# A change to a kernel

A Trainium2 kernel in raw Bass. Each change is traced through the code before it is run; then its result is given, and at the end why.

## The inputs

From the reference program:

~~~python
D_MODEL = 1024
BATCH = 1
SEQ = 256
DEPTH = 2
MEM_LEN = 256
Q_BLOCK = 128
RMS_EPS = 1e-6
SSM_WIDTH = D_MODEL // 2
SSM_GROUP = 16
SSM_GROUPS = SSM_WIDTH // SSM_GROUP
SSM_STATE = 64
SB_HEADS = 8
SB_HEAD_DIM = 64
SB_WIDTH = SB_HEADS * SB_HEAD_DIM
DA_HEADS = 4
DA_QK_DIM = 64
DA_V_DIM = 2 * DA_QK_DIM
DA_QK_WIDTH = DA_HEADS * 2 * DA_QK_DIM
DA_WIDTH = DA_HEADS * DA_V_DIM
ROT_DIM = DA_QK_DIM // 4
ROPE_THETA = 500000.0
N_BRANCH = 3
BRANCH_WIDTH = 512
XA_HEADS = 4
XA_HEAD_DIM = 128
XA_WIDTH = XA_HEADS * XA_HEAD_DIM
MLP_HIDDEN = 4 * D_MODEL
IN_SPLITS = (SSM_WIDTH, SB_WIDTH, SB_WIDTH, SB_WIDTH, DA_QK_WIDTH, DA_QK_WIDTH, DA_WIDTH, N_BRANCH * D_MODEL)
N_IN = sum(IN_SPLITS)
kernel_name = 'hybrid_s5_stickbreak_diffattn_gated'
~~~

The reference program's inputs, by name, type and shape:

~~~text
x: float32 [1, 256, 1024]
mem: float32 [1, 256, 1024]
positions: int32 [1, 256]
norm_mix: float32 [2, 1024]
w_in: float32 [2, 1024, 6656]
ssm_lam_re: float32 [2, 32, 64]
ssm_lam_im: float32 [2, 32, 64]
ssm_log_dt: float32 [2, 32]
ssm_b_re: float32 [2, 32, 64, 16]
ssm_b_im: float32 [2, 32, 64, 16]
ssm_c_re: float32 [2, 32, 16, 64]
ssm_c_im: float32 [2, 32, 16, 64]
ssm_d: float32 [2, 512]
ssm_w_glu: float32 [2, 512, 1024]
diff_lambda: float32 [2, 4, 64]
diff_subln: float32 [2, 128]
w_branch: float32 [2, 3, 512, 1024]
w_out: float32 [2, 1024, 1024]
norm_cross: float32 [2, 1024]
norm_mem: float32 [2, 1024]
w_xq: float32 [2, 1024, 512]
w_xkv: float32 [2, 1024, 1024]
w_xo: float32 [2, 512, 1024]
norm_mlp: float32 [2, 1024]
w_up: float32 [2, 1024, 4096]
w_down: float32 [2, 4096, 1024]
norm_final: float32 [1024]
~~~

## The kernel

This version passes the check below. Parts that the changes do not touch are left out, as marked.

~~~python
import math
from contextlib import ExitStack
import numpy as np
import concourse.bass as bass
from concourse import mybir
ALU = mybir.AluOpType
ACT = mybir.ActivationFunctionType
AX = mybir.AxisListType
F32 = mybir.dt.float32
F32R = mybir.dt.float32r
I32 = mybir.dt.int32
P = 128
DEPTH, D, T = 2, 1024, 256
NT = T // P
KD = D // P
BW = 512
KB = BW // P
HIDDEN = 4 * D
SB_PAIRS, HD = 4, 64
DA_HEADS = 4
XA_HEADS = 4
ROT, ROT_HALF = 16, 8
ROPE_THETA = 500000.0
RMS_EPS = 1e-6
GROUPS, GC, STATES = 32, 16, 64
STILES = GROUPS * STATES // P
BL = 4
NB = T // BL
PC = BL * GC
TAB_STEPS = 6
HALVES = [slice(0, PC), slice(PC, 2 * PC)]
X_PARTS = [slice(0, 2), slice(2, 4), slice(4, 8)]
BIG, NEG = 3.0e38, -1.0e30
TWO_PI = 2 * math.pi
PI_HI = float(np.float32(6.28125))
PI_MID = float(np.float32(TWO_PI - 6.28125))
PI_LO = float(np.float32(TWO_PI - 6.28125 - float(np.float32(TWO_PI - 6.28125))))
PI_SAFE = float(np.nextafter(np.float32(math.pi), np.float32(0)))
ROUND = 1.5 * 2.0 ** 23
CW = 1024
LO, HI = 7, 4
AHEAD = HI // 2
R_MIX, R_CROSS, R_MEM, R_MLP, R_D, R_SUBLN, R_LRE, R_LIM, R_DT, R_END = 0, 8, 16, 24, 32, 48, 49, 65, 96, 112
def plan():
    units, name = [], {}
    def add(key, *u):
        name[key] = len(units)
        units.append(u)
    def wide(key, mat, kind, c0, n=2):
        for i in range(n):
            if kind == "T":
                add((key, i), mat, "T", KD, 256, 0, c0 + 256 * i)
            else:
                add((key, i), mat, "N", 4, 512, 4 * (i % 2), c0 + 512 * (i // 2))
# ... lines 55 to 74 left out
    def up(g):
        for i in range(2):
            add(("up", g, i), "w_up", "T", KD, 256, 0, 512 * g + 256 * i)
    def down(g):
        for cb in range(2):
            add(("down", g, cb), "w_down", "N", 4, 512, 4 * g, 512 * cb)
    groups = HIDDEN // 512
    up(0)
    for g in range(1, groups):
        up(g)
        down(g - 1)
    down(groups - 1)
    return units, name
UNITS, AT_UNIT = plan()
NU = len(UNITS)
NC = 2 * NU
FIRST = [13, 12]
K_AT = [22, 25]
F_AT = [15, 18, 2 * (AT_UNIT["up", 0, 0] + 13) + 11, 2 * (AT_UNIT["up", 0, 0] + 13) + 14]
MIDWAY = []
def side_stages(l):
    side = {u: [] for u in range(-1, NU)}
    def after(u, *stage):
        side[u].append(stage)
    up0 = AT_UNIT["up", 0, 0]
    if l:
        after(-1, "turn_x", "mix", 0)
        after(-1, "mm_k", 1)
        after(-1, "turn_x", "mix", 1)
    after(-1, "norm", "mix")
    if l == 0:
# ... lines 106 to 109 left out
    for half in range(2):
# ... lines 111 to 118 left out
    def pre(tgt, u):
        after(u["ct"], "p_ct", tgt)
        for r in range(2):
            after(u["cv"][r], "p_cv", tgt, r)
        after(u["b0"], "p_b0", tgt)
        after(u["f"][0], "mm_f", tgt)
        after(u["f"][1], "p_f", tgt)
        for n in range(3):
            after(u["bt"][n], "p_bt", tgt, n)
        for at, k, part in u["ph"]:
            after(at, "p_ph", tgt, k, part)
# ... lines 130 to 197 left out
RANK = {"da_o": -1, "da_t": 1, "sb_p": 0, "da_p": 0, "sb_u": 1, "sb_s": 2, "da_s": 2, "da_c": 3, "da_n": 3,
        "ssm_in": 4, "ssm_out": 6}
SIDES = [side_stages(l) for l in range(DEPTH)]
ACT_PREP_EARLY = set(range(0, 16)) | set(range(AT_UNIT["up", 0, 0], NU))
DVE_PREP_EARLY = set(range(0, 6)) | set(range(AT_UNIT["up", 0, 0], NU))
ACT_EVAC_LAST = set(range(17, 23))
PREP_BEFORE_EVAC = set(range(AT_UNIT["up", 0, 0], NU))
# ... lines 205 to 222 left out
def opens(key):
    if key[0] in ("sv", "dq", "dk", "dv", "xv"):
        return key[1] == 0
    if key[0] == "wout":
        return key[1] % 2 == 0
    if key[0] == "down":
        return key[1] == 0
    return True
def closes(key):
    if key[0] in ("sv", "dq", "dk", "dv", "xv"):
        return key[1] == 1
    if key[0] == "wout":
        return key[1] % 2 == 1
    if key[0] == "down":
        return key[1] == HIDDEN // 512 - 1
    return True
TURN_BANKS = ["X0", "X1", "A2", "A3"]
# ... lines 240 to 254 left out
NORMS = ["mix", "cross", "mlp"]
NORM_SEQ = [(l, n) for l in range(DEPTH) for n in ("mix", "mem", "cross", "mlp") if n != "mem" or l == 0]
KEYS = [None] * NU
for _k, _i in AT_UNIT.items():
    KEYS[_i] = _k
BANKS = ["A0", "A1", "A2", "A3", "T0", "T1", "X0", "X1"]
USES = {b: [] for b in BANKS}
# ... lines 262 to 269 left out
OWN_SIGNAL = ("ssm_out", "sb_p", "da_p")
FULLS = {b: [k for k in USES[b] if not (k[1] in AT_UNIT or k[1] == ("down",) or k[1][0] in OWN_SIGNAL)] for b in BANKS}
class Signal:
    def __init__(self, ctx, nc, name, per_layer, credit=0, step=1, total=None):
        self.sem = ctx.enter_context(nc.semaphore(name))
        self.name, self.per_layer, self.credit, self.step, self.made = name, per_layer, credit, step, 0
        self.total = per_layer * DEPTH if total is None else total
    def value(self, layer, n):
        return layer * (self.per_layer * self.step) + (n * self.step + self.credit)
class Steps:
    def __init__(self, order, layer=None):
        self.order, self.n, self.last, self.layer = order, 0, None, layer
    def mid(self):
        self.n += 1
        self.last = (self.order, self.n)
        return self.order, 1
    def sig(self, signal, n=None):
        signal.made += 1
        n = signal.made - self.layer * signal.per_layer if n is None else n
        self.last = (signal.sem, signal.value(self.layer, n))
        return signal.sem, 1
    def mark(self, milestones):
        milestones.n += 1
        self.last = (milestones.order, milestones.n)
        return milestones.order, 1
    def at(self, signal, n):
        return signal.sem, signal.value(self.layer, n)
    def mine(self):
        return self.last
def hybrid_trunk(nc, a, out):
    with ExitStack() as ctx:
        def sb(name, shape, dt=F32):
            return ctx.enter_context(nc.sbuf_tensor("s_" + name, shape, dt))
        def sem(name):
            return ctx.enter_context(nc.semaphore(name))
        def signal(name, per_layer, credit=0, step=1, total=None):
            s = Signal(ctx, nc, name, per_layer, credit, step, total)
            signals.append(s)
            return s
        def counted(name, total, credit=0, step=1):
            return signal(name, 0, credit, step, total)
# ... lines 311 to 321 left out
        uB = sb("uB", [P, STILES, NB])
# ... lines 323 to 346 left out
        eps = sb("eps", [P, 2])
# ... lines 348 to 354 left out
        xn = gates[:, 0:8, :].rearrange("p (t k) n -> p t (k n)", t=NT)
# ... lines 356 to 368 left out
        uB_flat = uB[:, :, :].rearrange("p i n -> p (i n)")
# ... lines 370 to 376 left out
        def merged(cb):
            return (bT_hi[:, 0:4, :], bT_lo[:, 0:4, :]) if cb == 0 else (hT_hi[:, 4:8, :], hT_lo[:, 4:8, :])
        def macc(cb, j):
            return dv[:, j, :] if cb == 0 else st_y[:, 0, 512 * j:512 * j + 512]
# ... lines 381 to 383 left out
        bank = {b: ctx.enter_context(nc.psum_tensor("p_" + b, [P, 512], F32)) for b in BANKS}
# ... lines 385 to 391 left out
        half_rows = signal("half_rows", len(by_rows))
# ... lines 393 to 427 left out
        NJ = NT * DA_HEADS
# ... lines 429 to 435 left out
        mem_hi, mem_lo = signal("mem_hi", KD // 2), signal("mem_lo", KD // 2)
        xmax_ready, xw_ready = signal("xmax_ready", XA_HEADS), signal("xw_ready", XA_HEADS)
        xo_hi = signal("xo_hi", XA_HEADS)
        NUP = 2 * (HIDDEN // 512)
        up_copied = signal("up_copied", NUP)
        sq_made, hid_hi, hid_ready = signal("sq_made", NUP), signal("hid_hi", NUP), signal("hid_ready", NUP)
        act_order, dve_order, pool_order = sem("act_order"), sem("dve_order"), sem("pool_order")
        pos_landed = sem("pos_landed")
        sp_held = sem("sp_held")
        nf_landed, stored = sem("nf_landed"), sem("stored")
        consts_made, zeroed = sem("consts_made"), sem("zeroed")
        pre_act, pre_dve = sem("pre_act"), sem("pre_dve")
        end_act, end_dve = sem("end_act"), sem("end_dve")
        def full_at(l, b, stage):
            return full[b], FULLS[b].index((l, stage)) + 1
        def before(l, b, use):
            return free[b], USES[b].index((l, use))
        def freed(l, b, use):
            return free[b], USES[b].index((l, use)) + 1
        def chunk_src(g):
            l, c = divmod(g, NC)
            return a["weights"][l, c].rearrange("p (k n) -> p k n", k=UNITS[c // 2][2] // 2)
        def wslot(tile, u):
            return tile.rearrange("p (k n) -> p k n", k=UNITS[u][2] // 2)
        def f32(ap):
            return ap.bitcast(F32)
        gain_row = {"mix": R_MIX, "cross": R_CROSS, "mlp": R_MLP}
        SS, R0, VV, TT, RSTD = (stat[:, 2 * i:2 * i + 2] for i in range(5))
        SS1, SS0V, RMEM = stat[:, 36:38], stat[:, 38:40], stat[:, 64:66]
        dg = [ptmp[:, t * P:t * P + P] for t in range(NT)]
        DNB = [stat[:, 10 + 2 * i:12 + 2 * i] for i in range(2)]
        DMX = stat[:, 14:16]
        DRS = [stat[:, 16 + 2 * i:18 + 2 * i] for i in range(2)]
        DRR, DR2 = stat[:, 20:22], stat[:, 22:23]
        XRS = [stat[:, 24 + 2 * i:26 + 2 * i] for i in range(XA_HEADS)]
        XNB = [stat[:, 32 + 2 * i:34 + 2 * i] for i in range(XA_HEADS)]
        OSS, OR0, OVV, OTT, ORSTD = (stat[:, 40 + 4 * i:44 + 4 * i] for i in range(5))
        GSUB = stat[:, 60:61]
        XSCALE, DSCALE = float(P) ** -0.5, float(HD) ** -0.5
        DT, LD, DEC4, T1, T2 = (small[:, i, :] for i in range(5))
        RDEN, DECAY = DT, LD
        LB1, PART = small[:, 6:8, :], small[:, 8:12, :].rearrange("p (r n) i -> p r n i", r=2)
        TH, THR, COS, SIN = (small[:, i:i + 8, :] for i in (12, 20, 28, 36))
        THA, KK = TH, SIN
        TURN = small[:, 28:44, :].rearrange("p (r n) i -> p r n i", r=2)
        FACTORS = small[:, 44:60, :].rearrange("p (r n) i -> p r n i", r=2)
        RC, RS, RN, R2 = (stat[:, i:i + 2] for i in (66, 68, 70, 72))
        def norm_input(l, which, half, t):
            if which == "mem":
                return rows_landed, 1
            if which == "mix" and l == 0:
                return x_landed, 1
            if which == "mix":
                b = f"A{2 * half + t}"
                return free[b], sum(k[0] < l for k in USES[b])
            if which == "cross":
                return freed(l, f"A{2 * half + t}", ("wout", 2 * half))
            return freed(l, f"A{2 * (1 - half) + t}", ("xo", half))
        def angles(t):
            return 1 + TAB_STEPS + (t == 0)
        def by_place(ap):
            return ap.rearrange("p (k b j) -> p k j b", b=NB, j=BL)
        def by_tile(ap):
            return ap.rearrange("p (k n) -> p k n", n=T)
        def by_block(ap):
            return ap.rearrange("p (k j b) -> p k j b", b=NB, j=BL)
        def rows_done(u, t):
            return (chunk_done, 2 * u + 2) if t else (half_rows, by_rows.index(u) + 1)
        def x_part(t, key):
            cb = {"wout": lambda: key[1] // 2, "xo": lambda: key[1], "down": lambda: key[2]}[key[0]]()
            return x[:, t, 512 * cb:512 * cb + 512]
        def coming(l, u):
            if u < 0:
                return list(range(AHEAD)) if l == 0 else []
            n = l * NU + u + AHEAD
            return [n] if n < DEPTH * NU else []
        u_turn = nc.dram_tensor("u_turn", (DEPTH, BW, T), F32, kind="Internal").ap()
        k_turn = nc.dram_tensor("k_turn", (DEPTH, 2 * GC, STILES, PC), F32, kind="Internal").ap()
        f_turn = nc.dram_tensor("f_turn", (DEPTH, BL, 2, 2 * STILES, STATES), F32, kind="Internal").ap()
        y_turn = nc.dram_tensor("y_turn", (DEPTH, BW, T), F32, kind="Internal").ap()
        block = ctx.enter_context(nc.Block())
        @block.sync
        def _(sp):
            def load_chunk(g):
                if g >= LO:
                    sp.wait_ge(chunk_done.sem, g - LO + 1)
                sp.dma_start(wslot(raw[g % LO][:, :], g % NC // 2), chunk_src(g)).then_inc(raw_landed[g % LO], 16)
            def load(dst, src, landed):
                landed.made += 1
                sp.dma_start(dst, src).then_inc(landed.sem, 16)
            def load_params(t):
                load(col[:, :], a["col"][t], prm_landed)
            def load_matrices(t):
                load(dv[:, :, :], a["ssm_bc"][t], mat_landed)
            def load_b(t):
                load(bt[:, :, :, :], a["ssm_bt"][t], bt_landed)
            def turn_f(t, part, st):
                if part == 0:
                    sp.wait_ge(*st.at(*freed(0, "X0", ("mm_f", t))))
                    for r in range(2):
                        for h in range(2):
                            load(f_turn[t, :, h, STILES * r:STILES * r + STILES, :], fT[PC * r:PC * r + PC, PC * h:PC * h + PC],
                                 f_out)
                else:
                    sp.wait_ge(*st.at(f_out, 4 * (t + 1)))
                    for h in range(2):
                        for j in range(BL):
# ... lines 543 to 545 left out
            def spread_k(l, part, st):
                if part == 0:
                    use = ("mm_k", l)
                    sp.wait_ge(*st.at(*freed(l, stage_banks(use)[0], use)))
                    dst = k_turn[l].rearrange("p (m q) n -> q p m n", q=4)
                    for q in range(4):
                        load(dst[q], kst[32 * q:32 * q + 32, :, :], k_out)
                else:
                    sp.wait_ge(*st.at(k_out, 4))
                    for h in range(2):
                        for j in range(BL):
                            p = PC * h + GC * j
                            load(kt[p:p + GC, :, GC * j:PC], k_turn[l][GC * h:GC * h + GC, :, 0:PC - GC * j], k_in)
            def load_x_t(i):
                k = X_PARTS[i]
                load(x_t[:, k, :], a["x_t"][:, k, :], xt_landed[i])
            def turn_u(l, part, st):
                if part < 2:
                    sp.wait_ge(*st.at(*freed(l, ["A0", "A2"][part], ("u", part))))
                    load(u_turn[l].rearrange("(k p) n -> p k n", p=P)[:, 2 * part:2 * part + 2, :],
                         u_flat[:, 512 * part:512 * part + 512].rearrange("p (k n) -> p k n", n=T), u_out)
                else:
                    sp.wait_ge(*st.at(u_out, 2))
                    src = u_turn[l].rearrange("(i h c) (j b) -> h j c i b", h=2, c=GC, j=BL)
                    for h in range(2):
                        for j in range(BL):
                            p = PC * h + GC * j
                            load(uB[p:p + GC, :, :], src[h, j], u_in)
            def turn_y(l, part, st):
                if part == 0:
                    for i, b in enumerate(("A2", "A0")):
                        sp.wait_ge(*st.at(*freed(l, b, ("ssm_out", 2 * i))))
                    dst = y_turn[l].rearrange("(i h c) (j b) -> h j c i b", h=2, c=GC, j=BL)
                    for h in range(2):
                        for j in range(BL):
                            p = PC * h + GC * j
                            load(dst[h, j], y_flat[p:p + GC, :].rearrange("c (i b) -> c i b", b=NB), y_out)
                else:
                    sp.wait_ge(*st.at(y_out, 2 * BL))
                    load(gl, y_turn[l].rearrange("(k p) n -> p k n", p=P), y_in)
            for l in range(DEPTH):
                st = Steps(None, l)
                for c in range(NC):
# ... lines 589 to 602 left out
                    if l == 0 and c == 2 * AT_UNIT["up", 1, 0]:
                        sp.wait_ge(*st.at(prm_read, 1))
                        sp.wait_ge(*st.at(*freed(l, "A3", ("turn_x", "mlp", 1))))
                        load_params(1)
                    if l == 0 and c == 2 * AT_UNIT["up", 1, 1]:
# ... lines 608 to 615 left out
                        turn_u(l, (16, 17, 24).index(c), st)
                    if c in (2 * (FIRST[l] + 6) + 9, 2 * (FIRST[l] + 6) + 12):
                        turn_y(l, int(c == 2 * (FIRST[l] + 6) + 12), st)
                    if l == 0 and c == 2 * AT_UNIT[("gate", 0), 0]:
                        sp.wait_ge(*st.at(s_ready, KB))
                        load(mem_raw, a["mem"][0].rearrange("(t p) d -> p t d", p=P), rows_landed)
                        sp.wait_ge(*st.at(lam_made, 1))
                        load(mem_t[:, :, :], a["mem_t"], mem_landed)
            sp.wait_ge(chunk_done.sem, chunk_done.value(DEPTH - 1, 2 * AT_UNIT["up", 2, 0]))
            sp.dma_start(uB_flat, a["norm_final"].partition_broadcast(P))\
              .then_inc(nf_landed, 16)
            for t in range(NT):
                sp.wait_ge(end_dve, 7 + t)
                sp.dma_start(out[0].rearrange("(t p) d -> p t d", p=P)[:, t, :], xn[:, t, :]).then_inc(stored, 16)
            sp.wait_ge(stored, 16 * NT)
        @block.gpsimd
        def _(pool):
            for s in signals:
                if s.credit:
                    pool.sem_inc(s.sem, s.credit)
            nc.gpsimd.memset(kt[:, :, :], 0.0).then_inc(zeroed, 1)
            nc.gpsimd.memset(bN0[:, :, :, :], 0.0).then_inc(zeroed, 1)
            cst = Steps(consts_made)
            nc.gpsimd.memset(ident[:, :], 0.0).then_inc(*cst.mid())
            nc.gpsimd.memset(tri[:, :], 1.0).then_inc(*cst.mid())
# ... lines 641 to 656 left out
            def tt(o, i0, i1, op=ALU.mult):
                return nc.gpsimd.tensor_tensor(o, i0, i1, op)
# ... lines 659 to 665 left out
                def pair(m):
                    return m.unsqueeze(1).broadcast_to([P, 2, STILES])
# ... lines 668 to 680 left out
                def product(o, f, g):
                    tt(o, f, g[:, 0:1, :, :].broadcast_to([P, 2, 2, STILES])).then_inc(*st.mid())
                    tt(PART, f, g[:, 1:2, :, :].broadcast_to([P, 2, 2, STILES])).then_inc(*st.mid())
                    pool.wait_ge(*st.mine())
                    tt(o[:, 0], o[:, 0], PART[:, 1], ALU.subtract).then_inc(*st.mid())
                    ins = tt(o[:, 1], o[:, 1], PART[:, 0], ALU.add)
                    return ins
                def factor(i, n=1, step=1):
                    return FACTORS[:, :, i:i + step * (n - 1) + 1:step, :]
# ... lines 690 to 745 left out
        def _(act):
            def fn(o, i, f=ACT.Copy, **kw):
                return nc.scalar.activation(o, i, f, **kw)
            act.dma_start(x_t[:, X_PARTS[0], :], a["x_t"][:, X_PARTS[0], :]).then_inc(xt_landed[0].sem, 16)
            act.dma_start(col[:, :], a["col"][0]).then_inc(prm_landed.sem, 16)
            act.dma_start(stat[:, 62:64].bitcast(I32), a["positions"]).then_inc(pos_landed, 16)
            xt_landed[0].made += 1
            prm_landed.made += 1
            act.wait_ge(pre_dve, 1)
            for l in range(DEPTH):
# ... lines 756 to 758 left out
                def prep_chunk(g):
                    act.wait_ge(raw_landed[g % LO], 16 * (g // LO + 1))
                    if g >= HI:
                        act.wait_ge(chunk_done.sem, g - HI + 1)
                    fn(w_hi[g % HI][:, :], raw[g % LO][:, :]).then_inc(*st.sig(hi_made, g + 1 - l * NC))
                def prep(u):
                    prep_chunk(2 * u)
                    prep_chunk(2 * u + 1)
                def stats(which, half):
# ... lines 768 to 778 left out
                    if half == 0:
                        fn(SS0V, SS, ACT.Identity, scale=1.0 / D, bias=eps[:, 0:1]).then_inc(*st.mid())
                    else:
                        for t in range(NT):
                            fn(R0[:, t:t + 1], SS1[:, t:t + 1], ACT.Ln, scale=1.0 / D, bias=SS0V[:, t:t + 1])\
                                .then_inc(*st.mid())
                        act.wait_ge(*st.mine())
                        fn(R0, R0, ACT.Exp, scale=-0.5).then_inc(*st.sig(norm_r0))
                def norm(which):
                    if which == "mix" and l:
# ... lines 789 to 800 left out
                    for j, b in enumerate(TURN_BANKS):
                        act.wait_ge(*st.at(*full_at(l, b, ("turn_x", which, j // 2))))
                        for k in (0, 1):
                            fn(hT_hi[:, 2 * j + k, :], bank[b][:, k * T:k * T + T], ACT.Identity,
                               scale=col[:, g + 2 * j + k:g + 2 * j + k + 1]).then_inc(*st.sig(norm_hi))
                def p_dt(t):
                    act.wait_ge(*st.at(prm_landed, t + 1))
                    fn(DT, col[:, R_DT:R_DT + 16], ACT.Exp).then_inc(*st.sig(dt_ready))
                def p_angle(t):
                    act.wait_ge(*st.at(lam_dt, t + 1))
                    fn(DEC4, LD, ACT.Exp, scale=float(BL)).then_inc(*st.mid())
                    act.wait_ge(*st.mine())
                    fn(DECAY, LD, ACT.Exp).then_inc(*st.sig(decay_ready))
                    act.preload_act_table_set("trig_and_small")
                def p_cos(t):
                    act.wait_ge(*st.at(angle_ready, t + 1))
                    n = angles(t)
                    fn(THA[:, 0:n, :], THR[:, 0:n, :], ACT.Abs).then_inc(*st.mid())
                    fn(SIN[:, 0:n, :], THR[:, 0:n, :], ACT.Sin).then_inc(*st.mid())
                    act.wait_ge(*st.mine())
                    fn(COS[:, 0:n, :], THA[:, 0:n, :], ACT.Sin, scale=-1.0, bias=eps[:, 1:2]).then_inc(*st.sig(cs_ready))
                    act.preload_act_table_set("natural_log_exp_and_others")
                def p_f(t):
                    act.wait_ge(*st.at(*full_at(l, "X0", ("mm_f", t))))
                    fn(fT[:, :], bank["X0"][:, 0:P]).then_inc(*st.sig(*freed(l, "X0", ("mm_f", t))))
                def gated(n):
                    for i, bk in ((2, "T0"), (3, "T1")):
                        act.wait_ge(*st.at(*freed(l, bk, (("gate", n), i))))
# ... lines 829 to 834 left out
                    def take(o, bk, use, f=ACT.Copy, done=(chunk_done, 2 * u + 2), **kw):
                        act.wait_ge(*st.at(*done))
                        fn(o, bank[bk][:, :], f, **kw).then_inc(*st.sig(*freed(l, bk, use)))
                    def flat(o):
                        return o.rearrange("p k n -> p (k n)")
# ... lines 840 to 889 left out
                def stage(s):
# ... lines 891 to 924 left out
                    elif kind == "da_o":
                        qt = s[1]
                        act.wait_ge(*st.at(*full_at(l, "X1", s)))
                        fn(bT_hi[:, 8:12, qt * P:qt * P + P], bank["X1"][:, :].rearrange("p (h n) -> p h n", n=P),
                                  ACT.Identity, scale=GSUB).then_inc(*st.sig(da_hi))
                    elif kind == "mem_split":
                        j = s[1]
# ... lines 932 to 960 left out
                def later(s):
                    kind = s[0]
                    if kind == "sb_s":
                        z = z_b[s[1] % 2]
                        act.wait_ge(*st.at(*freed(l, "X0", s)))
                        act.wait_ge(*st.at(*freed(l, "X1", s)))
                        fn(nl, z, ACT.Abs).then_inc(*st.mid())
                        act.wait_ge(*st.mine())
                        fn(nl, nl, ACT.Exp, scale=-1.0).then_inc(*st.mid())
                        act.wait_ge(*st.mine())
                        fn(nl, nl, ACT.Ln, bias=1.0).then_inc(*st.sig(ln_ready))
                    elif kind == "da_s":
                        j = s[1]
                        nk = P * (j // DA_HEADS + 1)
                        act.wait_ge(*st.at(dmax_ready, j + 1))
                        for c in range(2):
                            ins = fn(p_b[j % 2][:, c, 0:nk], p_b[j % 2][:, c, 0:nk], ACT.Exp, scale=DSCALE,
                                     bias=DNB[j % 2][:, c:c + 1], accum_out=DRS[j % 2][:, c:c + 1])
                            ins.then_inc(*st.sig(dexp_ready)) if c else ins.then_inc(*st.mid())
                    elif kind == "da_n":
                        qt = s[1]
                        act.wait_ge(*st.at(oss_ready, qt + 1))
                        fn(OR0, OSS, ACT.Ln, scale=1.0 / P, bias=eps[:, 0:1]).then_inc(*st.mid())
                        act.wait_ge(*st.mine())
                        fn(OR0, OR0, ACT.Exp, scale=-0.5).then_inc(*st.sig(o_r0))
                    elif kind == "gelu":
                        for i, b in enumerate(("A2", "A0")):
                            act.wait_ge(*st.at(y_done, 2 * i + 2))
                            fn(y_flat[:, 512 * i:512 * i + 512], bank[b][:, :], ACT.Gelu_apprx_tanh)\
                                .then_inc(*st.sig(*freed(l, b, ("ssm_out", 2 * i))))
                        act.preload_act_table_set("natural_log_exp_and_others")
                    elif kind == "gelu_split":
                        act.wait_ge(*st.at(y_in, 1))
                        for i in range(2):
                            fn(bT_hi[:, 2 * i:2 * i + 2, :], gl[:, 2 * i:2 * i + 2, :]).then_inc(*st.sig(gelu_hi))
                for u in range(-1, NU):
                    nxt = coming(l, u)
                    if u >= 0 and u not in PREP_BEFORE_EVAC | ACT_EVAC_LAST:
# ... lines 999 to 1012 left out
                        evac(u)
                    for n in nxt[n_first:]:
                        prep(n)
                    for s in SIDES[l][u]:
                        act.wait_ge(*st.mine())
                        later(s)
                act.wait_ge(*st.mine())
            for half in range(2):
                for t in range(NT):
                    b = f"A{2 * half + t}"
                    act.wait_ge(free[b].sem, free[b].value(0, free[b].total))
                    if half:
                        act.wait_ge(end_act, 1 + t)
                    c = slice(512 * half, 512 * half + 512)
                    fn(squares[t], x[:, t, c], ACT.Square, accum_out=(SS1 if half else SS)[:, t:t + 1])\
                        .then_inc(end_act, 1)
            act.wait_ge(end_act, 4)
            fn(SS0V, SS, ACT.Identity, scale=1.0 / D, bias=eps[:, 0:1]).then_inc(end_act, 1)
            act.wait_ge(end_act, 5)
            for t in range(NT):
                fn(R0[:, t:t + 1], SS1[:, t:t + 1], ACT.Ln, scale=1.0 / D, bias=SS0V[:, t:t + 1]).then_inc(end_act, 1)
            act.wait_ge(end_act, 7)
            fn(R0, R0, ACT.Exp, scale=-0.5).then_inc(end_act, 1)
        @block.vector
        def _(dve):
            V = nc.vector
            def newton(c, r0, ss, n, v, t, r):
                V.tensor_scalar(v, ss, 1.0 / n, RMS_EPS, ALU.mult, ALU.add).then_inc(*c.mid())
                V.tensor_tensor(t, r0, r0, ALU.mult).then_inc(*c.mid())
                dve.wait_ge(*c.mine())
                V.tensor_tensor(t, t, v, ALU.mult).then_inc(*c.mid())
                dve.wait_ge(*c.mine())
                V.tensor_scalar(t, t, -0.5, 1.5, ALU.mult, ALU.add).then_inc(*c.mid())
                dve.wait_ge(*c.mine())
                V.tensor_tensor(r, r0, t, ALU.mult).then_inc(*c.mid())
                dve.wait_ge(*c.mine())
            def reduce_angle(c, th, k, o):
                V.tensor_scalar(k, th, 1.0 / TWO_PI, ROUND, ALU.mult, ALU.add).then_inc(*c.mid())
                dve.wait_ge(*c.mine())
                V.tensor_scalar(k, k, ROUND, None, ALU.subtract).then_inc(*c.mid())
                dve.wait_ge(*c.mine())
                V.scalar_tensor_tensor(out=o, in0=k, scalar=-PI_HI, in1=th, op0=ALU.mult, op1=ALU.add)\
                 .then_inc(*c.mid())
                dve.wait_ge(*c.mine())
                V.scalar_tensor_tensor(out=o, in0=k, scalar=-PI_MID, in1=o, op0=ALU.mult, op1=ALU.add)\
                 .then_inc(*c.mid())
                dve.wait_ge(*c.mine())
                V.scalar_tensor_tensor(out=o, in0=k, scalar=-PI_LO, in1=o, op0=ALU.mult, op1=ALU.add)\
                 .then_inc(*c.mid())
                dve.wait_ge(*c.mine())
            pst, mst = Steps(dve_order), Steps(pre_dve)
            V.memset(eps[:, 0:1], RMS_EPS).then_inc(*pst.mid())
            V.memset(eps[:, 1:2], math.pi / 2).then_inc(*pst.mark(mst))
            dve.wait_ge(*pst.mine())
            for l in range(DEPTH):
                st = Steps(dve_order, l)
                dve.sem_clear(dve_order)
                def tt(o, i0, i1, op=ALU.mult):
                    return V.tensor_tensor(o, i0, i1, op)
                def flat(o):
                    return o.rearrange("p k n -> p (k n)")
                def rope_angles():
                    dve.wait_ge(pos_landed, 16)
                    V.tensor_copy(stat[:, 10:12], stat[:, 62:64].bitcast(I32)).then_inc(*st.mid())
                    dve.wait_ge(*st.mine())
                    power = -np.arange(0, ROT, 2, dtype=np.float32) / np.float32(ROT)
                    inv = (np.float32(ROPE_THETA) ** power).astype(np.float32)
                    ang = TH[:, 7, :].rearrange("p (t j) -> p t j", t=NT)
                    for j in range(ROT_HALF):
                        V.tensor_scalar(ang[:, :, j], stat[:, 10:12], float(inv[j]), None, ALU.mult).then_inc(*st.mid())
                def lambdas(kind):
                    if kind == "lam_sum":
# ... lines 1085 to 1092 left out
                    for i in range(DEPTH):
# ... lines 1094 to 1096 left out
                        dve.wait_ge(*st.mine())
                        V.tensor_scalar(lam_all[:, 0, i:i + 1], lam_all[:, 0, i:i + 1], init, None, ALU.subtract)\
                            .then_inc(*st.mid())
                        V.memset(lam_all[:, 1, i:i + 1], 1.0 - init).then_inc(*(st.mid() if i == 0 else st.sig(lam_made)))
                def prep_chunk(g):
                    dve.wait_ge(hi_made.sem, g + 1)
                    tt(w_lo[g % LO][:, :], raw[g % LO][:, :], f32(w_hi[g % HI][:, :]), ALU.subtract)\
                        .then_inc(*st.sig(lo_made, g + 1 - l * NC))
                def prep(u):
                    prep_chunk(2 * u)
                    prep_chunk(2 * u + 1)
                def p_params(t):
                    dve.wait_ge(*st.at(prm_landed, t + 1))
                    V.tensor_copy(lam[:, :], lam_all[:, :, t:t + 1].rearrange("p a b -> p (a b)")).then_inc(*st.mid())
                    dve.wait_ge(*st.mine())
                    tt(GSUB, col[:, R_SUBLN:R_SUBLN + 1], lam[:, 1:2]).then_inc(*st.sig(prm_read))
                def stats(which):
# ... lines 1114 to 1122 left out
                    dve.wait_ge(*st.mine())
                    V.tensor_scalar(TT, TT, -0.5, 1.5, ALU.mult, ALU.add).then_inc(*st.mid())
                    dve.wait_ge(*st.mine())
                    if which in ("mem", "mix"):
                        tt(RMEM if which == "mem" else RC, R0, TT).then_inc(*st.mid())
                    if which == "mix":
                        if l == 0:
# ... lines 1130 to 1138 left out
                    if which == "mlp":
                        tt(R2, R0, TT).then_inc(*st.mid())
                        dve.wait_ge(*st.mine())
                        tt(R2, R2, R2).then_inc(*st.mid())
                def row():
                    dve.wait_ge(*st.at(*full_at(l, "A1", ("row",))))
                    V.tensor_copy(r_row[:, :], bank["A1"][:, 0:T]).then_inc(*st.sig(*freed(l, "A1", ("row",))))
                    dve.wait_ge(*st.mine())
                def put_u():
                    dve.wait_ge(*st.at(chunk_done, 2 * AT_UNIT["u", 1] + 2))
                    for i, bk in enumerate(("A0", "A2")):
                        tt(by_block(u_flat[:, 512 * i:512 * i + 512]), by_place(bank[bk][:, :]),
                           by_place(r_row[:, :]).broadcast_to([P, 2, BL, NB])).then_inc(*st.sig(*freed(l, bk, ("u", i))))
# ... lines 1152 to 1174 left out
                def p_angle(t):
                    dve.wait_ge(*st.at(sum_ready, t + 1))
                    V.reciprocal(RDEN, T1).then_inc(*st.sig(den_ready))
                def p_cos(t):
                    n = angles(t)
                    dve.wait_ge(*st.at(theta_ready, t + 1))
                    reduce_angle(st, TH[:, 0:n, :], KK[:, 0:n, :], THR[:, 0:n, :])
                    V.tensor_scalar(THR[:, 0:n, :], THR[:, 0:n, :], PI_SAFE, -PI_SAFE, ALU.min, ALU.max)\
                     .then_inc(*st.sig(angle_ready))
                def products(raw, r, f, n, o):
                    q = [o[:, 1024 * i:1024 * i + n * STILES * GC].rearrange("p (n i c) -> p n i c", n=n, c=GC) for i in range(2)]
                    for i, m in enumerate((r, 1 - r)):
                        tt(q[i], raw[:, m, :, :].unsqueeze(1).broadcast_to([P, n, STILES, GC]),
                           FACTORS[:, i, f:f + n, :].unsqueeze(3).broadcast_to([P, n, STILES, GC])).then_inc(*st.mid())
                    dve.wait_ge(*st.mine())
                    return q
                def early(t):
                    return att[:, 0:2048] if t == 0 else qk[:, :, :].rearrange("p k n -> p (k n)")
                def p_ct(t):
                    dve.wait_ge(*st.at(mat_landed, t + 1))
                    V.tensor_scalar(c_raw[:, 1, :, :], c_raw[:, 1, :, :], -1.0, None, ALU.mult).then_inc(*st.mid())
                    dve.wait_ge(*st.mine())
                    for r in range(2):
                        V.tensor_copy(ct[:, r, :, 0:GC], c_raw[:, r, :, :]).then_inc(*(st.sig(ct0_ready) if r else st.mid()))
                def p_cv(t, r):
                    dve.wait_ge(*st.at(pow_ready, t + 1))
                    q = products(c_raw, r, 0, BL - 1, early(t))
                    tt(ct[:, r, :, GC:PC].rearrange("p i (n c) -> p n i c", c=GC), q[0], q[1],
                       ALU.subtract if r else ALU.add).then_inc(*st.sig(ct_ready))
# ... lines 1204 to 1217 left out
                def p_k(t):
                    use = ("mm_k", t)
                    b = stage_banks(use)[0]
                    src = bank[b][:, 0:BL * PC].rearrange("p (m c) -> p m c", c=PC)
                    dve.wait_ge(*st.at(*full_at(l, b, use)))
                    V.tensor_copy(kst[:, :, GC:PC], src[:, :, GC:PC]).then_inc(*st.mid())
                    tt(kst[:, :, 0:GC], src[:, :, 0:GC], diag_d, ALU.add).then_inc(*st.sig(*freed(l, b, use)))
                def p_bt(t, n):
                    if n == 0:
                        dve.wait_ge(*st.at(bt_landed, t + 1))
                        dve.wait_ge(*st.at(f_in, 2 * BL * (t + 1)))
                        for i in range(2):
                            tt(st_y[:, i, :], bT[:, i], bF[:, i]).then_inc(*st.mid())
                    elif n == 1:
                        for i in range(2):
                            tt(bF[:, 1 - i], bT[:, i], bF[:, 1 - i]).then_inc(*st.mid())
                    else:
                        tt(bT[:, 0], st_y[:, 0, :], st_y[:, 1, :], ALU.subtract).then_inc(*st.mid())
                        tt(bT[:, 1], bF[:, 0], bF[:, 1], ALU.add).then_inc(*st.sig(bt_ready))
# ... lines 1237 to 1264 left out
                    def turned(r):
                        return phase[:, r, sl, 1:NB].unsqueeze(1).broadcast_to([P, 2, 4, NB - 1])
# ... lines 1267 to 1284 left out
                    def back(r):
                        return phase[:, r, sl, :].unsqueeze(1).broadcast_to([P, 2, 4, NB])
# ... lines 1287 to 1291 left out
                def residual(key, banks):
                    for t, b in enumerate(banks):
                        dve.wait_ge(*st.at(*rows_done(AT_UNIT[key], t)))
                        use = ("down",) if key[0] == "down" else ("wout", key[1] - 1) if key[0] == "wout" else key
                        if key[0] == "down":
                            ins = V.scalar_tensor_tensor(out=x_part(t, key), in0=bank[b][:, :], scalar=R2[:, t:t + 1],
                                                         in1=x_part(t, key), op0=ALU.mult, op1=ALU.add)
                        else:
                            ins = tt(x_part(t, key), x_part(t, key), bank[b][:, :], ALU.add)
                        ins.then_inc(*st.sig(*freed(l, b, use)))
                def evac(u):
# ... lines 1303 to 1307 left out
                    def take(o, bk, use):
                        dve.wait_ge(*st.at(chunk_done, 2 * u + 2))
                        V.tensor_copy(o, bank[bk][:, :]).then_inc(*st.sig(*freed(l, bk, use)))
                    def scaled(o, scale=1.0):
                        dve.wait_ge(*st.at(chunk_done, 2 * u + 2))
                        V.scalar_tensor_tensor(out=o, in0=bank[b[0]][:, :].rearrange("p (k n) -> p k n", n=T), scalar=scale,
                                               in1=r_row[:, :].unsqueeze(1).broadcast_to([P, 2, T]),
                                               op0=ALU.mult, op1=ALU.mult).then_inc(*st.sig(*freed(l, b[0], key)))
# ... lines 1316 to 1384 left out
                def stage(s):
# ... lines 1386 to 1436 left out
                    elif kind == "da_s":
# ... lines 1438 to 1449 left out
                        dve.wait_ge(*st.mine())
                        V.tensor_scalar(DNB[j % 2], DMX, -DSCALE, None, ALU.mult).then_inc(*st.sig(dmax_ready))
                    elif kind == "da_c":
                        qt = s[1]
# ... lines 1454 to 1494 left out
                def later(s):
                    kind = s[0]
                    if kind == "sb_s":
                        z = z_b[s[1] % 2]
                        dve.wait_ge(*st.at(ln_ready, s[1] + 1))
                        V.scalar_tensor_tensor(out=nl, in0=z, scalar=0.0, in1=nl, op0=ALU.max, op1=ALU.add)\
                         .then_inc(*st.sig(nl_ready))
                    elif kind == "da_s":
                        j = s[1]
                        nk = P * (j // DA_HEADS + 1)
                        p = p_b[j % 2]
                        dve.wait_ge(*st.at(dexp_ready, j + 1))
                        V.reciprocal(DRR, DRS[j % 2]).then_inc(*st.mid())
                        dve.wait_ge(*st.mine())
                        tt(DR2, DRR[:, 1:2], lam[:, 0:1]).then_inc(*st.mid())
                        V.tensor_scalar(p[:, 0, 0:nk], p[:, 0, 0:nk], DRR[:, 0:1], None, ALU.mult).then_inc(*st.mid())
                        dve.wait_ge(*st.mine())
                        V.scalar_tensor_tensor(out=p[:, 0, 0:nk], in0=p[:, 1, 0:nk], scalar=DR2,
                                                      in1=p[:, 0, 0:nk], op0=ALU.mult, op1=ALU.add)\
                                                          .then_inc(*st.sig(dw_ready))
                    elif kind == "p_cv":
                        p_cv(*s[1:])
                    elif kind == "p_bt":
                        p_bt(*s[1:])
                    elif kind == "p_ph":
                        p_ph(*s[1:])
                    elif kind == "p_b0":
                        p_b0(s[1])
                    elif kind == "ssm_in":
                        ssm_in(s[1])
                    elif kind == "da_n":
                        qt = s[1]
                        o4 = o_b.rearrange("p (h n) -> p h n", n=P)
                        sq4 = att[:, 0:512].rearrange("p (h n) -> p h n", n=P)
                        tt(sq4, o4, o4).then_inc(*st.mid())
                        dve.wait_ge(*st.mine())
                        V.tensor_reduce(OSS, sq4, AX.X, ALU.add).then_inc(*st.sig(oss_ready))
                        dve.wait_ge(*st.at(o_r0, qt + 1))
                        newton(st, OR0, OSS, P, OVV, OTT, ORSTD)
                        tt(o4, o4, ORSTD.unsqueeze(2).broadcast_to([P, 4, P])).then_inc(*st.sig(on_ready))
                    elif kind == "gelu_split":
                        for i in range(2):
                            dve.wait_ge(*st.at(gelu_hi, i + 1))
                            tt(bT_lo[:, 2 * i:2 * i + 2, :], gl[:, 2 * i:2 * i + 2, :], f32(bT_hi[:, 2 * i:2 * i + 2, :]),
                               ALU.subtract).then_inc(*st.sig(gelu_ready))
                for u in range(-1, NU):
                    nxt = coming(l, u)
                    if u >= 0 and u not in PREP_BEFORE_EVAC:
                        evac(u)
                    n_first = len(nxt) if u in DVE_PREP_EARLY else 0
                    for n in nxt[:n_first]:
                        prep(n)
                    if u in PREP_BEFORE_EVAC:
                        evac(u)
                    for s in SIDES[l][u]:
                        if s in (("p_angle", 0), ("p_ct", 0)):
                            prep_chunk(2 + (s[0] == "p_ct"))
                            n_first = AHEAD
                        if st.last:
                            dve.wait_ge(*st.mine())
                        stage(s)
                    scores = [s for s in SIDES[l][u] if s[0] == "da_s"]
                    for n in nxt[n_first:]:
                        prep_chunk(2 * n)
                        for s in scores:
                            dve.wait_ge(*st.mine())
                            later(s)
                        prep_chunk(2 * n + 1)
                    for s in SIDES[l][u]:
                        if s not in scores:
                            dve.wait_ge(*st.mine())
                            later(s)
                dve.wait_ge(*st.mine())
            est = Steps(end_dve)
            dve.wait_ge(nf_landed, 16)
            for t in range(NT):
                V.tensor_tensor(xn[:, t, :], x[:, t, :], uB[:, :, :].rearrange("p i n -> p (i n)"), ALU.mult)\
                 .then_inc(*est.mid())
            dve.wait_ge(end_act, 8)
            V.scalar_tensor_tensor(out=VV, in0=SS1, scalar=1.0 / D, in1=SS0V, op0=ALU.mult, op1=ALU.add)\
             .then_inc(*est.mid())
            dve.wait_ge(*est.mine())
            for t in range(NT):
                V.scalar_tensor_tensor(out=TT[:, t:t + 1], in0=R0[:, t:t + 1], scalar=R0[:, t:t + 1],
                                       in1=VV[:, t:t + 1], op0=ALU.mult, op1=ALU.mult).then_inc(*est.mid())
            dve.wait_ge(*est.mine())
            V.tensor_scalar(TT, TT, -0.5, 1.5, ALU.mult, ALU.add).then_inc(*est.mid())
            dve.wait_ge(*est.mine())
            for t in range(NT):
                V.tensor_scalar(xn[:, t, :], xn[:, t, :], R0[:, t:t + 1], TT[:, t:t + 1], ALU.mult, ALU.mult)\
                 .then_inc(*est.mid())
        @block.tensor
        def _(pe):
            mm = nc.tensor.matmul
            def turn(o, i, n=P):
                return nc.tensor.transpose(o, i, ident[0:n, 0:n])
            pe.wait_ge(consts_made, 8)
            def turn_rows(b, j, src):
                for k in (0, 1):
                    for t in range(NT):
                        c = (2 * j + k) * P
                        ins = turn(bank[b][:, k * T + t * P:k * T + t * P + P], src[:, t, c:c + P])
                return ins
            for l in range(DEPTH):
                st = Steps(None, l)
                def three(o, lhi, llo, rhi, rlo, first, last, **kw):
                    mm(o, lhi, rhi, start=first, stop=False, **kw)
                    mm(o, lhi, rlo, start=False, stop=False, **kw)
                    return mm(o, llo, rhi, start=False, stop=last, **kw)
# ... lines 1604 to 1638 left out
                def unit(u, late):
# ... lines 1640 to 1645 left out
                    for half in range(2):
                        g = l * NC + 2 * u + half
                        for w in inputs(key, half):
                            pe.wait_ge(*st.at(*w))
                        pe.wait_ge(hi_made.sem, g + 1)
                        pe.wait_ge(lo_made.sem, g + 1)
                        wh, wl = wslot(w_hi[g % HI][:, :], u), wslot(w_lo[g % LO][:, :], u)
                        if kind == "T":
# ... lines 1654 to 1888 left out
_INS = ["x", "x_t", "mem", "mem_t", "positions", "col", "ssm_bc", "ssm_bt", "weights", "diff_lambda", "norm_final"]
def _columns(i):
    col = np.zeros((DEPTH, P, R_END), np.float32)
    for r, name, n in ((R_MIX, "norm_mix", KD), (R_CROSS, "norm_cross", KD), (R_MEM, "norm_mem", KD),
                       (R_MLP, "norm_mlp", KD), (R_SUBLN, "diff_subln", 1)):
        col[:, :, r:r + n] = i[name].reshape(DEPTH, n, P).transpose(0, 2, 1)
    skip = i["ssm_d"].reshape(DEPTH, BL, 4, 2, GC).transpose(0, 2, 3, 4, 1)
    col[:, :, R_D:R_D + BL] = skip.reshape(DEPTH, P, BL)
    for r, name in ((R_LRE, "ssm_lam_re"), (R_LIM, "ssm_lam_im")):
        col[:, :, r:r + STILES] = i[name].reshape(DEPTH, STILES, P).transpose(0, 2, 1)
    col[:, :, R_DT:R_DT + STILES] = i["ssm_log_dt"].reshape(DEPTH, STILES, 2).transpose(0, 2, 1).repeat(STATES, axis=1)
    return col
def _matrices(i):
    b = [i[n].reshape(DEPTH, STILES, 2, STATES, GC).transpose(0, 2, 3, 1, 4) for n in ("ssm_b_re", "ssm_b_im")]
    c = [i[n].reshape(DEPTH, STILES, 2, GC, STATES).transpose(0, 2, 4, 1, 3) for n in ("ssm_c_re", "ssm_c_im")]
    return np.stack([m.reshape(DEPTH, P, STILES * GC) for m in b + c], axis=2).reshape(DEPTH, P, NT, BW)
def _by_place(i):
    b = np.stack([i[n].reshape(DEPTH, STILES, 2, STATES, GC) for n in ("ssm_b_re", "ssm_b_im")], axis=1)
    b = b.transpose(0, 3, 5, 1, 2, 4)[:, :, None].repeat(BL, axis=2)
    return b.reshape(DEPTH, P, 2, STILES, STATES)
def _chunks(i):
    out = np.empty((DEPTH, NC, P, CW), np.float32)
    for l in range(DEPTH):
        for c in range(NC):
            mat, kind, kt, cols, k0, c0 = UNITS[c // 2]
            m = i[mat[0]][l, mat[1]] if isinstance(mat, tuple) else i[mat][l]
            n, k0 = kt // 2, k0 + kt // 2 * (c % 2)
            out[l, c] = m[k0 * P:(k0 + n) * P, c0:c0 + cols].reshape(n, P, cols).transpose(1, 0, 2).reshape(P, CW)
    return out
def _turned(m):
    return m[0].T.reshape(KD, P, T).transpose(1, 0, 2)
def kernel(**inputs):
# ... lines 1921 to 1930 left out
    for name in _INS:
        v = _np.ascontiguousarray(laid[name])
        arrays[f"in_{name}"] = v
        args[name] = nc.dram_tensor(f"in_{name}", v.shape, mybir.dt.from_np(v.dtype), kind="ExternalInput").ap()
    out = nc.dram_tensor("out_0", (1, T, D), F32, kind="ExternalOutput").ap()
# ... lines 1936 to 1939 left out
~~~

## The check

Each version is built for the chip and then run in the instruction-level simulator with its race detector on. The run must end, and the outputs must be finite and agree with the reference within bounds. A version can fail by a data race, a semaphore race, a deadlock, NaN or inf, wrong values, a read of memory that it has not written, or a refusal by the build. The simulator fills memory that was never written with NaN and refuses most reads of bytes that still belong to an earlier tile. The race detector takes semaphore waits and drains, with what follows from them, as order. Queue order serves between TensorE's matmuls and transposes, except in the row-tile case below; on another engine it does not order a compute instruction's write after an earlier compute instruction's read, whatever the distance. It also counts as data races, when nothing orders them, two engines on one PSUM bank and 32-partition quadrant, reads included; two matmuls from different row tiles of one tiling mode into one bank and quadrant; and two Pool instructions in which different Q7 cores both read or both write the same 16 partitions, the cores being counted from each operand's start partition. A wait on an engine's compute instruction covers its earlier compute instructions. Most reads of SBUF or PSUM bytes last written under another tensor's name are refused, padding included.

## Change 1, to the kernel above

~~~diff
--- before.py
+++ after.py
@@ -90,6 +90,7 @@
 NC = 2 * NU
 FIRST = [13, 12]
 K_AT = [22, 25]
+END = 640
 F_AT = [15, 18, 2 * (AT_UNIT["up", 0, 0] + 13) + 11, 2 * (AT_UNIT["up", 0, 0] + 13) + 14]
 MIDWAY = []
 def side_stages(l):
@@ -445,7 +446,7 @@
         nf_landed, stored = sem("nf_landed"), sem("stored")
         consts_made, zeroed = sem("consts_made"), sem("zeroed")
         pre_act, pre_dve = sem("pre_act"), sem("pre_dve")
-        end_act, end_dve = sem("end_act"), sem("end_dve")
+        end_act, end_dve, end_scaled = sem("end_act"), sem("end_dve"), sem("end_scaled")
         def full_at(l, b, stage):
             return full[b], FULLS[b].index((l, stage)) + 1
         def before(l, b, use):
@@ -625,7 +626,8 @@
             sp.dma_start(uB_flat, a["norm_final"].partition_broadcast(P))\
               .then_inc(nf_landed, 16)
             for t in range(NT):
-                sp.wait_ge(end_dve, 7 + t)
+                sp.wait_ge(end_dve, 10 + t)
+                sp.wait_ge(end_scaled, 1 + t)
                 sp.dma_start(out[0].rearrange("(t p) d -> p t d", p=P)[:, t, :], xn[:, t, :]).then_inc(stored, 16)
             sp.wait_ge(stored, 16 * NT)
         @block.gpsimd
@@ -1022,17 +1024,21 @@
                     b = f"A{2 * half + t}"
                     act.wait_ge(free[b].sem, free[b].value(0, free[b].total))
                     if half:
-                        act.wait_ge(end_act, 1 + t)
+                        act.wait_ge(end_act, 3)
                     c = slice(512 * half, 512 * half + 512)
                     fn(squares[t], x[:, t, c], ACT.Square, accum_out=(SS1 if half else SS)[:, t:t + 1])\
                         .then_inc(end_act, 1)
-            act.wait_ge(end_act, 4)
-            fn(SS0V, SS, ACT.Identity, scale=1.0 / D, bias=eps[:, 0:1]).then_inc(end_act, 1)
-            act.wait_ge(end_act, 5)
-            for t in range(NT):
-                fn(R0[:, t:t + 1], SS1[:, t:t + 1], ACT.Ln, scale=1.0 / D, bias=SS0V[:, t:t + 1]).then_inc(end_act, 1)
+                    if half:
+                        act.wait_ge(end_act, 4 + 2 * t)
+                        fn(R0[:, t:t + 1], SS1[:, t:t + 1], ACT.Ln, scale=1.0 / D, bias=SS0V[:, t:t + 1]).then_inc(end_act, 1)
+                if half == 0:
+                    act.wait_ge(end_act, 2)
+                    fn(SS0V, SS, ACT.Identity, scale=1.0 / D, bias=eps[:, 0:1]).then_inc(end_act, 1)
             act.wait_ge(end_act, 7)
             fn(R0, R0, ACT.Exp, scale=-0.5).then_inc(end_act, 1)
+            act.wait_ge(end_dve, 9)
+            for t in range(NT):
+                fn(xn[:, t, END:], xn[:, t, END:], ACT.Identity, scale=RC[:, t:t + 1]).then_inc(end_scaled, 1)
         @block.vector
         def _(dve):
             V = nc.vector
@@ -1064,6 +1070,11 @@
             V.memset(eps[:, 0:1], RMS_EPS).then_inc(*pst.mid())
             V.memset(eps[:, 1:2], math.pi / 2).then_inc(*pst.mark(mst))
             dve.wait_ge(*pst.mine())
+            est = Steps(end_dve)
+            def gained(half):
+                c = slice(512 * half, 512 * half + 512)
+                for t in range(NT):
+                    V.tensor_tensor(xn[:, t, c], x[:, t, c], uB_flat[:, c], ALU.mult).then_inc(*est.mid())
             for l in range(DEPTH):
                 st = Steps(dve_order, l)
                 dve.sem_clear(dve_order)
@@ -1539,6 +1550,9 @@
                                ALU.subtract).then_inc(*st.sig(gelu_ready))
                 for u in range(-1, NU):
                     nxt = coming(l, u)
+                    if l + 1 == DEPTH and u + 1 == NU:
+                        dve.wait_ge(nf_landed, 16)
+                        gained(0)
                     if u >= 0 and u not in PREP_BEFORE_EVAC:
                         evac(u)
                     n_first = len(nxt) if u in DVE_PREP_EARLY else 0
@@ -1565,11 +1579,7 @@
                             dve.wait_ge(*st.mine())
                             later(s)
                 dve.wait_ge(*st.mine())
-            est = Steps(end_dve)
-            dve.wait_ge(nf_landed, 16)
-            for t in range(NT):
-                V.tensor_tensor(xn[:, t, :], x[:, t, :], uB[:, :, :].rearrange("p i n -> p (i n)"), ALU.mult)\
-                 .then_inc(*est.mid())
+            gained(1)
             dve.wait_ge(end_act, 8)
             V.scalar_tensor_tensor(out=VV, in0=SS1, scalar=1.0 / D, in1=SS0V, op0=ALU.mult, op1=ALU.add)\
              .then_inc(*est.mid())
@@ -1580,9 +1590,10 @@
             dve.wait_ge(*est.mine())
             V.tensor_scalar(TT, TT, -0.5, 1.5, ALU.mult, ALU.add).then_inc(*est.mid())
             dve.wait_ge(*est.mine())
+            V.tensor_tensor(RC, R0, TT, ALU.mult).then_inc(*est.mid())
+            dve.wait_ge(*est.mine())
             for t in range(NT):
-                V.tensor_scalar(xn[:, t, :], xn[:, t, :], R0[:, t:t + 1], TT[:, t:t + 1], ALU.mult, ALU.mult)\
-                 .then_inc(*est.mid())
+                V.tensor_scalar(xn[:, t, 0:END], xn[:, t, 0:END], RC[:, t:t + 1], None, ALU.mult).then_inc(*est.mid())
         @block.tensor
         def _(pe):
             mm = nc.tensor.matmul
~~~

### Trace

1. The diff, in order.
- `END = 640` is a column split of the final rows.
- A semaphore `end_scaled` is added.
- SP waits for `end_dve` 10 + t instead of 7 + t, and for `end_scaled` 1 + t, before each store of `xn[:, t, :]`.
- ACT's tail reorders `end_act`: squares of half 0, then `SS0V`, then a square and `Ln` per t for half 1. After `Exp` it waits for `end_dve` 9 and scales `xn[:, t, 640:]` by `RC`.
- DVE defines `est` and `gained(half)` before the layer loop. `gained` writes `xn[:, t, c]` from `x[:, t, c]` and `uB_flat[:, c]`.
- In layer 1 at u = NU-1, DVE waits for `nf_landed` 16 and runs `gained(0)`, ahead of `evac`.
- The old full-width product is removed with its `nf_landed` wait, and `gained(1)` stands there.
- `RC = R0 * TT` is new, and DVE scales `xn[:, t, 0:640]` only.

2. ACT's counts. Squares of half 0 give 1 and 2. `wait_ge(end_act, 2)` precedes `SS0V`, which gives 3. Half 1, t = 0: wait 3, square gives 4, wait 4, `Ln` gives 5. For t = 1: wait 3, square gives 6, wait 4 + 2 = 6, `Ln` gives 7. Wait 7, `Exp` gives 8. DVE waits for `end_act` 8 as before. `squares[t]` is rewritten only after 3, which covers both earlier squares. Each `Ln` reads its own `SS1` column after its producer, and `SS0V` after 3. Nothing is left open in this order.

3. `end_dve` counts. `gained(0)` gives 1, 2; `gained(1)` gives 3, 4; `VV` 5; the two `TT` products 6, 7; `tensor_scalar` on `TT` 8; `RC` 9; the two final scales 10, 11. ACT's wait for 9 therefore covers `RC` and all four gained writes. SP's 10 + t and 1 + t match the DVE and ACT scales of row tile t. The constants agree.

4. Do the ACT and DVE scales overlap? DVE has columns 0 to 639 and ACT 640 to 1023 of each t, 640 + 384 = 1024. Both only read `RC`, which is `stat[:, 66:68]` and two columns wide. A `[P, 1]` scale is legal for an ACTIVATE. DVE waits on `est.mine()` = 9 before its own scale, so the read of `RC` and the in-place update of `xn` follow their writers.

5. Is the numeric form kept? Before, the product was xn * R0 * TT; now it is xn * (R0 * TT). The same factor results up to rounding. `RC` is the layer's mix statistic; it is overwritten only after the closing `dve.wait_ge(*st.mine())` of layer 1. Its readers left out cannot be listed, but DVE's own are covered by that wait.

6. Is `uB_flat` ready for `gained(0)`? The gain is loaded once layer 1 has passed `2 * AT_UNIT["up", 2, 0]` chunks, and its landing adds 16 to `nf_landed`. DVE waits for 16 directly before `gained(0)`. SP's waits before that load, its `load_chunk` waits included, depend on work earlier than the last unit, so no cycle arises. `gained(1)` follows in program order and inherits the wait.

7. Who writes `x[:, t, 0:512]` last? `plan` ends with `down(groups - 1)`, which adds ("down", 7, 0) at NU-2 and ("down", 7, 1) at NU-1. `x_part` takes cb = key[2], so NU-2 writes columns 0:512 and NU-1 writes 512:1024. `closes` is true at group 7. Thus `residual` at NU-2 issues on DVE, for t = 0 and 1, a `scalar_tensor_tensor` into `x_part(t, key)`, and signals `free[b]`. The value is final when `gained(0)` reads it; the question is whether that write has finished.

8. DVE from that residual to `gained(0)`, by hand. At u = NU-2, `coming(1, NU-2)` gives n = NU + NU-2 + 2 = 2 NU, not below DEPTH * NU, so `nxt` is empty. NU-2 is in `PREP_BEFORE_EVAC`, so `evac(NU-2)` runs in the second place. No `prep_chunk` follows, and its `hi_made` wait is absent. Then come the loops over `SIDES[1][NU-2]`; their `dve.wait_ge(*st.mine())` runs only for a listed stage. At u = NU-1 the next instruction is `dve.wait_ge(nf_landed, 16)`, then the product reading `x[:, 0, 0:512]`.

9. Could `nf_landed` carry the order? SP waits for a `chunk_done` value at up(2) of layer 1 before that load, and for nothing of unit NU-2. Its completion says nothing of the last residual. `residual` itself waits on `rows_done` before the write, not after it. The wait on `st.mine()` that did cover it stands after the unit loop; the old product came after that wait. The moved product for half 0 now comes before it.

10. Does the DVE queue order the read? The Trainium skill's Vector engine page says that the drain between DVE ops does not make a same-engine read-after-write safe, and that a semaphore is needed; it also reports stale reads of the tail. The page says one intervening op removed the effect as measured. For t = 0 the residual of t = 1 intervenes, while for t = 1 the product of t = 0 intervenes. That is a measurement and not an order which the check's detector takes: it takes waits and drains. So `x[:, t, 0:512]` is written and then read with nothing printed between.

11. What could close it? A stage in `SIDES[1][NU-2]`, or a wait inside `evac` after the residual; lines 130 to 197 and parts of `evac` are left out. The printed preparations in `F_AT` at these late units belong to layer 0 preparing layer 1, and no printed line gives layer 1 a stage there. This stays a doubt, not a closure.

12. Is writing `xn[:, :, 0:512]` before the last evacuation safe? `xn` is a view of `gates[:, 0:8, :]`. The last down unit's matmuls may still run, and their stationary operands lie in buffers whose definitions are left out. No printed line puts the hidden activations in `gates`; nothing further follows.

13. `gained(1)` comes after `dve.wait_ge(*st.mine())`, whose last signal is the final residual at NU-1 in what is printed, and a wait covers earlier instructions. `x[:, t, 512:]` is ordered. ACT reading `x` at the same time is read against read.

14. Forecast: the counts, split and stores hold. The fault met first would be the unguarded read by `gained(0)` of columns just written by the NU-2 residual on the same DVE queue, a data race on every schedule unless a left-out line waits there.

Verdict before the run: it fails with a data race (chance of passing: 22 in 100).

### Result

The version failed with a data race.

~~~text
RaceCondition: Single-core race (core 0)
READ(s_x) without proper synchronization with prior op WRITE(s_x) which is DVE instruction #1171, but this READ is only synchronized with DVE instructions through #1168.
Prior Instruction I-5915 : DVE TensorScalarPtr wait:S[half_rows]>=21 out=[dt.float32@s_x_set:[[2048, 128], [1, 512]]] in=[dt.float32@p_A0_set:[[512, 128], [1, 512]], dt.float32@s_stat_set+72:[[74, 128], [1, 1]], dt.float32@s_x_set:[[2048, 128], [1, 512]]] op0=AluOpType.mult reverse0=False op1=AluOpType.add reverse1=False apply_transpose=False is_tensor_scalar_addr=False is_scalar_tensor_tensor=True is_tensor_tensor_scan=False negate_second_output=False  update:S[A0_free]++1
Current Instruction I-5919 : DVE TensorTensor wait:S[nf_landed]>=16 out=[dt.float32@s_gates_set:[[4096, 128], [1, 512]]] in=[dt.float32@s_x_set:[[2048, 128], [1, 512]], dt.float32@s_uB_set:[[1024, 128], [1, 512]]] op=AluOpType.mult  update:S[end_dve]++1
~~~

## Trying a fix

Steps 7 to 10 found it. I-5915, DVE #1171, is the NU-2 residual for t = 0: `s_stat_set+72` is `R2`, and it signals `A0_free`. I-5919 is the first product of `gained(0)`, synchronized only through #1168. It needs a wait on the residuals' last signal, `st.mine()`.

~~~diff
--- before.py
+++ after.py
@@ -1553,4 +1553,5 @@
                     if l + 1 == DEPTH and u + 1 == NU:
                         dve.wait_ge(nf_landed, 16)
+                        dve.wait_ge(*st.mine())
                         gained(0)
                     if u >= 0 and u not in PREP_BEFORE_EVAC:
~~~

In layer 1 `st.last` is set by the t = 1 residual of NU-2 or by something later on DVE, so the wait covers both writes of columns 0:512. It waits only on work already issued, adds no increment and leaves every count alone. The remaining risk is a fault hidden so far: `xn` lies in `gates`, and an earlier reader of those columns in a left-out line might still be open. DVE has itself already waited for the unit's `rows_done`, which makes that less likely. Chance of passing: 85 in 100.

The patched version passed the check.

The pass confirms that one wait on `st.mine()` gives the missing order, and that no further fault showed in the check; the patched version was not run on a chip. The patch cures the fault. It keeps the early half product, the ACT share and the column split. `gained(1)` already follows such a wait.

## Why change 1 failed

The deciding rule is that the DVE queue alone does not make a read after an earlier write safe; the Trainium skill's Vector engine page states it, and the check takes semaphore waits and drains, with what follows from them, as order. Before the change, the layer's closing `dve.wait_ge(*st.mine())` stood ahead of the whole product. That page's measurement of one intervening op leaves harm on a chip unclear here.

The trace in hindsight. The forecast was right. Steps 8 to 10 decided it. One detail in step 11 is false: "The printed preparations in `F_AT` at these late units". The lines that use `F_AT` are left out; read as a chunk number, as the form of SP's printed conditions suggests, its last entry is 2 * (up0 + 13) + 14, which lies in unit up0 + 20, while 16 `up` and 16 `down` units put NU-2 at up0 + 30. Step 11 rightly left the unseen stages and `evac` as a doubt; the message settles that no wait there covers the write. Step 12 rested on left-out definitions; the patched version's pass shows no fault in the check from the early write of `xn`.

To carry over. When a DVE read is moved ahead of a layer's closing wait, find the last write to any of those columns and require a drain or a wait that covers that write: on its own signal, on that of a later compute instruction of the same engine, or on a signal of another engine that itself waited for the write. A wait on a DMA issued before the write does not stand in for it.
